# A change to a kernel

A Trainium2 kernel in Tile. Each change is traced through the code before it is run; then its result is given, and at the end why.

## The inputs

From the reference program:

~~~python
D_MODEL = 1024
BATCH = 1
SEQ = 512
DEPTH = 1
CHUNK = 64
N_ATTN_HEADS = 8
HEAD_DIM = 64
D_ATTN = N_ATTN_HEADS * HEAD_DIM
D_LRU = D_MODEL - D_ATTN
N_LRU_BLOCKS = 8
LRU_BLOCK = D_LRU // N_LRU_BLOCKS
CONV_WIDTH = 4
LRU_C = 8.0
N_IDX_HEADS = 8
IDX_DIM = 64
TOPK_MAX = 256
Q_BLOCK = 128
NUM_BUCKETS = 32
MAX_DISTANCE = 128
D_FF = 2816
N_MOD = 9
EPS = 1e-6
SPLIT_SIZES = (D_ATTN, D_ATTN, D_ATTN, N_IDX_HEADS * IDX_DIM, IDX_DIM, N_IDX_HEADS, D_LRU, D_LRU)
D_IN = sum(SPLIT_SIZES)
kernel_name = "hymba_dsa_rglru_macaron_block"
_drawn_inputs = setup_inputs
def setup_inputs(seed: int = 0) -> dict:
    key = jax.random.key(seed)
    ks = jax.random.split(key, 40)
    f32 = jnp.float32
    def nrm(k, shape, scale):
        return jax.random.normal(k, shape, f32) * scale
    def gain(k, shape):
        return 1.0 + 0.1 * jax.random.normal(k, shape, f32)
    L, D = DEPTH, D_MODEL
    a0 = jax.random.uniform(ks[20], (L, D_LRU), f32, 0.9, 0.999)
    a_base = a0 ** (1.0 / LRU_C)
    lru_lambda = jnp.log(a_base) - jnp.log1p(-a_base)
    return {
        "x": nrm(ks[0], (BATCH, SEQ, D), 1.0),
        "c": nrm(ks[1], (BATCH, D), 1.0),
        "w_ada": nrm(ks[2], (L, D, N_MOD * D), 0.5 * D ** -0.5),
        "b_ada": nrm(ks[3], (L, N_MOD * D), 0.02),
        "ffn1_pre_g": gain(ks[4], (L, D)),
        "ffn1_post_g": gain(ks[5], (L, D)),
        "ffn1_w_gate": nrm(ks[6], (L, D, D_FF), D ** -0.5),
        "ffn1_w_up": nrm(ks[7], (L, D, D_FF), D ** -0.5),
        "ffn1_w_down": nrm(ks[8], (L, D_FF, D), D_FF ** -0.5),
        "mix_pre_g": gain(ks[9], (L, D)),
        "mix_post_g": gain(ks[10], (L, D)),
        "w_in": nrm(ks[11], (L, D, D_IN), D ** -0.5),
        "rel_bias": nrm(ks[12], (NUM_BUCKETS, N_ATTN_HEADS), 0.5),
        "lru_conv_w": nrm(ks[13], (L, CONV_WIDTH, D_LRU), CONV_WIDTH ** -0.5),
        "lru_conv_b": nrm(ks[14], (L, D_LRU), 0.02),
        "lru_w_a": nrm(ks[15], (L, N_LRU_BLOCKS, LRU_BLOCK, LRU_BLOCK), LRU_BLOCK ** -0.5),
        "lru_b_a": nrm(ks[16], (L, D_LRU), 0.02),
        "lru_w_i": nrm(ks[17], (L, N_LRU_BLOCKS, LRU_BLOCK, LRU_BLOCK), LRU_BLOCK ** -0.5),
        "lru_b_i": nrm(ks[18], (L, D_LRU), 0.02),
        "lru_lambda": lru_lambda,
        "attn_out_g": gain(ks[21], (L, D_ATTN)),
        "lru_out_g": gain(ks[22], (L, D_LRU)),
        "w_out": nrm(ks[23], (L, D, D), D ** -0.5),
        "ffn2_pre_g": gain(ks[24], (L, D)),
        "ffn2_post_g": gain(ks[25], (L, D)),
        "ffn2_w_gate": nrm(ks[26], (L, D, D_FF), D ** -0.5),
        "ffn2_w_up": nrm(ks[27], (L, D, D_FF), D ** -0.5),
        "ffn2_w_down": nrm(ks[28], (L, D_FF, D), D_FF ** -0.5),
    }
def setup_inputs(seed=0):
    import zlib
    import numpy as np
    out = dict(_drawn_inputs(seed))
    spreads = {}
    factors = {'ffn1_post_g': 2.82,
     'lru_conv_b': 4.772,
     'lru_b_a': 64.0,
     'lru_b_i': 64.0,
     'attn_out_g': 2.692,
     'ffn2_pre_g': 2.874,
     'ffn2_post_g': 3.955,
     'lru_w_a': 3.559,
     'lru_out_g': 4.956}
    for name, (base, spread) in spreads.items():
        noise = np.random.default_rng([zlib.crc32(name.encode()), seed]).standard_normal(out[name].shape)
        drawn = base * np.exp(spread * noise) if base else spread * noise
        out[name] = __import__('jax').numpy.asarray(drawn.astype(out[name].dtype))
    for name, factor in factors.items():
        out[name] = (out[name] * factor).astype(out[name].dtype)
    return out
~~~

## The kernel

This version passes the check below. Parts that the changes do not touch are left out, as marked.

~~~python
import concourse.bass as bass
from concourse import mybir
# ... lines 3 to 8 stand in the diff
PSUM = bass.MemoryType.PSUM
P = 128
S = 512
D = 1024
ND = D // P
FF = 2816
THIRDS = ((0, 7), (7, 14), (14, 22))
NH = 8
TOPK = 128
EPS = 1e-6
NEG = -3.0e38
MASKED = -1.0e30
RAW = 3
RING = 6
AHEAD = 4
NSTART = 3
NHALF = 10
COLS = {}
_at = 0
for _name, _n in (("c", 8), ("b_ada", 72), ("g1pre", 8), ("g1post", 8), ("gmpre", 8), ("gmpost", 8),
                  ("g2pre", 8), ("g2post", 8), ("gattn", 4), ("glru", 4), ("convw", 16), ("convb", 4),
                  ("b_a", 4), ("b_i", 4), ("lam", 4)):
# ... lines 31 to 37 stand in the diff
    def __init__(self, src, shape, lo):
        self.src, self.shape, self.lo_eng = src, shape, lo
        self.uses = 0
        self.raw = self.hi = self.lo = None
class Item:
    def __init__(self, us, fn, load=None):
        self.us, self.fn, self.load = us, fn, load
        if load is not None:
            load.uses += 1
class Blocks:
    def __init__(self, tiles):
        self.tiles = tiles
    def __getitem__(self, k):
        return self.tiles[k // 4][:, k % 4]
    def pair(self, e, tok=FULL):
        return self.tiles[e // 2][:, 2 * (e % 2):2 * (e % 2) + 2, tok]
def two(ap):
    return ap.unsqueeze(1).to_broadcast([P, 2, ap.shape[1]])
class Build:
    def __init__(self, tc, pools, ins, out):
        self.tc, self.nc = tc, tc.nc
        (self.const, self.blkp, self.ring, self.work, self.small, self.psum, self.dram) = pools
        self.i = ins
        self.out = out
        self.items = []
# ... lines 63 to 74 stand in the diff
        return self.work.tile([P, 2, 256], F32, name=name, tag="w2")
    def bank(self, tag):
        return self.psum.tile([P, S], F32, name=tag, tag=tag, bufs={"mm": 4, "wo": 2, "aux": 2}[tag])
# ... lines 78 to 80 left out
    def aux(self):
        return self.bank("aux")
    def col(self, name, k=0, n=1):
        a = COLS[name] + k
        return self.cols[:, a:a + n]
    def add_bg(self, gen, rate=1.0, first=False):
        self.bg.append([gen, 0.0, rate, first])
        return gen
    def step(self, e):
        if e[3]:
            with self.tc.high_priority():
                return next(e[0])
        return next(e[0])
# ... lines 94 to 102 left out
    def drain(self, gen):
        for e in list(self.bg):
            if e[0] is gen:
                try:
                    while True:
# ... lines 108 to 113 stand in the diff
    def feed_dma(self):
        while self.nd < len(self.order) and self.waiting < RAW:
            l = self.order[self.nd]
            l.raw = self.ring.tile([P] + list(l.shape), F32, name="raw", tag="raw", bufs=RAW)
# ... lines 118 to 120 left out
    def split(self, l):
        nc = self.nc
        l.hi = self.ring.tile([P] + list(l.shape), F32R, name="hi", tag="hi", bufs=RING)
        l.lo = self.ring.tile([P] + list(l.shape), F32R, name="lo", tag="lo", bufs=RING)
        nc.scalar.activation(l.hi, l.raw, AF.Copy)
        eng = nc.gpsimd if l.lo_eng == "pool" else nc.vector
        eng.tensor_tensor(l.lo, l.raw, l.hi.bitcast(F32), op=ALU.subtract)
# ... lines 128 to 135 left out
    def run(self):
# ... lines 137 to 142 left out
        done = 0
        for it in self.items:
            if it.load is None:
                it.fn()
            else:
                done = max(done, pos[id(it.load)])
# ... lines 149 to 153 left out
            self.tick(it.us)
    def add(self, us, fn, load=None):
        self.items.append(Item(us, fn, load))
# ... lines 157 to 162 stand in the diff
                    loads[k] = make(k)
                def fn(l, k=k, half=half):
# ... lines 165 to 171 stand in the diff
        for q, kt in enumerate(kts):
# ... lines 173 to 198 stand in the diff
            nc.tensor.transpose(pb[:, c * P:(c + 1) * P], s3[:, c:c + 1].to_broadcast([P, P]), self.ident)
        r = self.w2("rf") if n == 4 else self.small.tile([P, 256], F32, name="r", tag="r", bufs=2)
        nc.scalar.activation(r[:, :n * P], pb[:, :n * P], AF.Copy)
        res.append(r)
        yield 0.6
# ... lines 204 to 209 left out
        nc.gpsimd.tensor_scalar(h32, u, gamma, 0.0 if beta is None else beta, op0=ALU.mult, op1=ALU.add)
    def make_h(self, x, r, hi, lo, gamma, beta, eng=None):
# ... lines 212 to 215 left out
        nc.vector.tensor_tensor(lo, h32, hi.bitcast(F32), op=ALU.subtract)
# ... lines 217 to 222 left out
        nc.vector.tensor_tensor(lo, h32, hi.bitcast(F32), op=ALU.subtract)
    def square_pair(self, st, src, eng):
        nc = self.nc
        first = "sum" not in st
        sq = self.sum_tile() if first else self.w2p("sq")
# ... lines 228 to 231 left out
            eng.tensor_tensor(st["sum"], st["sum"], sq, op=ALU.add)
    def sum_tile(self):
        return self.small.tile([P, 2, 256], F32, name="ssum", tag="ssum", bufs=3)
    def square_one(self, st, k, src, eng):
        nc = self.nc
        if k == 0:
            st["sum"] = self.sum_tile()
        part = st["sum"][:, k % 2]
        if k < 2:
            nc.scalar.activation(part, src, AF.Square)
        else:
# ... lines 243 to 258 stand in the diff
                for j in range(2):
                    nc.gpsimd.tensor_scalar(z[:, j], t[:, j], a[:, 2 * e + j:2 * e + j + 1], 0.0, op0=ALU.mult, op1=ALU.add)
                nc.gpsimd.tensor_tensor(x, x, z, op=ALU.add)
# ... lines 262 to 267 left out
            if hs is None:
                nc.sync.dma_start(self.out[:, 2 * e:2 * e + 2, tok], x)
            else:
                self.square_pair(st2, x, nc.vector)
# ... lines 272 to 281 stand in the diff
            yield 1.3
    def mod_chain(self, w, acc, k0, n):
        nc = self.nc
        for k in range(n):
# ... lines 286 to 288 left out
            else:
                nc.vector.scalar_tensor_tensor(acc, w[:, k], ck, acc, op0=ALU.mult, op1=ALU.add)
    def mod_task(self):
        nc = self.nc
        ng = 14
# ... lines 294 to 300 stand in the diff
        yield 3.0
        acc = {}
        for g in range(ng + 1):
# ... lines 304 to 317 left out
        pt = self.aux()
# ... lines 319 to 333 left out
    def m(self, j):
        return self.modc[:, 8 * j:8 * j + 8]
    def start(self):
# ... lines 337 to 340 left out
        w0 = [None] * ND
        groups = ((0,), (1,), (2, 3), (4, 5), (6, 7))
# ... lines 343 to 354 stand in the diff
            w0[k] = Load(self.i["w0"][k], (6, P), "pool")
            w0[k].raw = self.ring.tile([P, 6, P], F32, name="raw", tag="raw", bufs=RAW)
            nc.sync.dma_start(w0[k].raw, w0[k].src)
# ... lines 358 to 364 stand in the diff
        fetch_w(0)
        fetch(1)
# ... lines 367 to 369 left out
        self.eps = c.tile([P, 1], F32, name="eps")
        nc.vector.memset(self.eps, EPS)
        self.modc = c.tile([P, 72], F32, name="modc")
        self.cs = c.tile([P, 8], F32, name="cs")
# ... lines 374 to 380 stand in the diff
            k, n = g[0], 256 * len(g)
            accs[k] = self.small.tile([P, 512], F32, name="macc", tag="macc", bufs=2)
            step = 8 // len(wa[k])
            for e, w in enumerate(wa[k]):
                self.mod_chain(w, accs[k][:, :n], e * step, step)
        for d in range(ND):
            sq = self.w2("sq")
            nc.scalar.activation(sq, self.X[d], AF.Square)
            if d == 0:
                total = sq
            else:
                nc.vector.tensor_tensor(total, total, sq, op=ALU.add)
        res = []
        for _ in self.rstd_steps(total.unsqueeze(1), 1, 4, D, res):
# ... lines 395 to 437 left out
    def first_product(self, ps, l, j, k):
        hi, lo = self.h
# ... lines 440 to 443 left out
    def act_tile(self, f, pg, pu, tok):
# ... lines 445 to 448 left out
        nc.vector.tensor_tensor(a[:, :n], pu[:, :n], sg[:, :n], op=ALU.mult)
        hi, lo = self.act[0][f][:, tok], self.act[1][f][:, tok]
        nc.scalar.activation(hi, a[:, :n], AF.Copy)
        nc.vector.tensor_tensor(lo, a[:, :n], hi.bitcast(F32), op=ALU.subtract)
# ... lines 453 to 464 stand in the diff
                    new_act(f0)
                    ps = self.mm()
                    self.product(ps, l, self.h, FULL, range(8))
                    state[j] = ps
# ... lines 469 to 471 left out
            for j in range(2):
                lo = "pool" if first and f0 == 0 and j else "dve"
                self.add(5.2, one(j), Load(gu[f - (NSTART if first else 0), j], (8, P), lo))
        def gate_up_half(k):
            f, j = divmod(k, 2)
            def fn(l, half, tok):
                new_act(0)
                ps = self.mm()
                self.product(ps[:, :256], l, self.h, tok, range(8))
                state[f, j, half] = ps
                if (f, 1 - j, half) in state:
                    self.act_tile(f, state[f, 0, half], state[f, 1, half], tok)
            return fn
        def down(t, d, nf):
            def fn(l):
                ps = self.mm()
# ... lines 488 to 494 stand in the diff
            self.add(0.65 * nf, fn, Load(downs[t][d], (nf, P), "dve"))
        for t, (f0, f1) in enumerate(THIRDS):
            nf = f1 - f0
            fs = range(f0, f1)
            if t == 0 and first:
                def st():
                    new_act(0)
                    self.start()
                    self.add_bg(self.mod_task(), 0.75)
# ... lines 504 to 511 stand in the diff
            if t < 2:
                for d in range(ND):
                    down(t, d, nf)
            else:
# ... lines 516 to 546 stand in the diff
                self.tick(50.0)
        self.add(0.0, fn)
class Mixer:
    def __init__(self, b):
        self.b, self.nc = b, b.nc
    def plan(self):
# ... lines 553 to 559 left out
        def load(n, lo="pool"):
            return Load(win[index[n]], (8, P), lo)
        early = [("k", 0), ("k", 1), ("k", 2), ("k", 3), ("q", 0)] + names[:5]
        def half_piece(n):
            def fn(l, half, tok):
                if n == early[0] and half == 0:
                    self.setup()
                ps = b.mm()
# ... lines 568 to 582 stand in the diff
                if j == 0:
                    vb.extend(b.bank("mm") for _ in range(4))
                for t in range(4):
                    tk = slice(t * P, (t + 1) * P)
                    for q in range(2):
                        kt = 2 * j + q
                        nc.tensor.matmul(vb[t], b.h[0][kt][:, tk], l.hi[:, q], start=(kt == 0), stop=False)
# ... lines 590 to 622 stand in the diff
        self.nid = c.tile([P, P], BF16, name="nid")
# ... lines 624 to 639 stand in the diff
        kind, j = n
        if kind == "qi":
            nc.scalar.activation(self.qi[:, j, tok], ps, AF.Copy)
            if half and j == 0:
                self.index_task_ = b.add_bg(self.index_task(), 2.0)
        elif kind == "kw":
            if half == 0:
                self.widx = b.w2("widx")
            nc.scalar.activation(self.widx[0:8, tok], ps[0:8], AF.Copy)
            nc.scalar.activation(self.kidx[64:128, tok], ps[64:128], AF.Copy)
# ... lines 650 to 656 stand in the diff
            nc.scalar.activation(self.gl[j], ps, AF.Copy)
            if j == 0:
                self.lru_task_ = b.add_bg(self.lru_task(), 0.8)
        elif kind == "k":
            nc.scalar.activation(self.k[:, j, tok], ps, AF.Copy)
        elif kind == "q":
            nc.scalar.activation(self.q[:, j, tok], ps, AF.Copy, scale=0.125)
# ... lines 664 to 671 stand in the diff
        nc.scalar.activation(t[2], t[1], AF.Exp)
        nc.vector.tensor_scalar(t[1], t[2], 2.0, None, op0=ALU.add)
        nc.vector.reciprocal(t[3], t[1])
        nc.vector.tensor_tensor(t[1], t[2], t[3], op=ALU.mult)
        nc.vector.tensor_tensor(t[2], t[1], t[1], op=ALU.mult)
        yield 1.0
        n = 9
        nc.vector.memset(t[3], 1.0 / (2 * n + 1))
        for k in range(n - 1, -1, -1):
            nc.vector.tensor_tensor(t[4], t[3], t[2], op=ALU.mult)
            nc.vector.tensor_scalar(t[3], t[4], 1.0 / (2 * k + 1), None, op0=ALU.add)
            if k % 3 == 0:
                yield 0.5
        nc.vector.tensor_tensor(t[4], t[3], t[1], op=ALU.mult)
        nc.vector.tensor_scalar(t[0], t[0], 0.0, None, op0=ALU.max)
        nc.vector.scalar_tensor_tensor(t[3], t[4], 2.0, t[0], op0=ALU.mult, op1=ALU.add)
        nc.vector.tensor_scalar(self.c4, t[3], 4.0, None, op0=ALU.mult)
        nc.vector.tensor_scalar(self.nc4, t[3], -4.0, None, op0=ALU.mult)
        nc.vector.tensor_scalar(self.bgate, b.col("b_a", 0, 8), 0.5, None, op0=ALU.mult)
# ... lines 691 to 697 stand in the diff
        yield 2.0
        for q in range(2):
            pt = b.aux()
# ... lines 701 to 710 left out
    def index_task(self):
        b, nc = self.b, self.nc
        yield 1.5
        pt = b.aux()
        for i in range(4):
# ... lines 716 to 824 stand in the diff
            nc.vector.reciprocal(rs, sm)
            nc.gpsimd.tensor_scalar(lg, lg, rs, 0.0, op0=ALU.mult, op1=ALU.add)
            self.soft[u, e] = lg
    def turned(self, u):
# ... lines 829 to 831 left out
        for e in range(2):
            lg = self.soft.pop((u, e))
# ... lines 834 to 836 left out
            pt = b.w2("pt")
# ... lines 838 to 845 left out
        ps = b.aux()
# ... lines 847 to 853 left out
    def attention_step(self, s):
        b = self.b
        with b.tc.high_priority():
# ... lines 857 to 860 left out
                if s >= 1 and s + 1 < len(UNITS):
                    self.load_bias(s + 1)
# ... lines 863 to 872 stand in the diff
        tok = HALVES[half]
        st, res = {}, []
# ... lines 875 to 885 stand in the diff
            tc.tile_pool(name="ring", bufs=1) as ring, tc.tile_pool(name="work", bufs=6) as work, \
            tc.tile_pool(name="small", bufs=4) as small, tc.tile_pool(name="psum", bufs=1, space=PSUM) as psum, \
            tc.tile_pool(name="dram", bufs=1, space=bass.MemoryType.DRAM) as dram, \
# ... lines 889 to 912 left out
    wa = a["w_ada"][0]
    first = wa[:, :2048].reshape(8, P, 2, 8, P)
# ... lines 915 to 918 left out
        gu = np.stack([tiles(a[f"ffn{w}_w_gate"][0]), tiles(a[f"ffn{w}_w_up"][0])], axis=1)
# ... lines 920 to 928 left out
    qi, ki, wx = wi[:, 1536:2048], wi[:, 2048:2112], wi[:, 2112:2120]
    xl, gl = wi[:, 2120:2632], wi[:, 2632:3144]
    kw = np.concatenate([wx, np.zeros((D, 56), np.float32), ki], axis=1)
    xg = np.stack([tiles(xl), tiles(gl)], axis=1).reshape(8, P, 8, P)
    o["win"] = np.concatenate([tiles(qi), tiles(kw), xg, tiles(k), tiles(q)], axis=0)
    o["wv"] = v.reshape(4, 2, P, S).transpose(0, 2, 1, 3)
    o["wout"] = tiles(a["w_out"][0])
    lw = np.zeros((P, 8, P), np.float32)
    for which, name in enumerate(("lru_w_a", "lru_w_i")):
# ... lines 938 to 951 left out
    nf = np.maximum(n, 1).astype(np.float32)
# ... lines 953 to 973 left out
~~~

## The check

Each version is built for the chip and then run in the instruction-level simulator with its race detector on. The run must end, and the outputs must be finite and agree with the reference within bounds. A version can fail by a data race, a semaphore race, a deadlock, NaN or inf, wrong values, a read of memory that it has not written, or a refusal by the build. The simulator fills memory that was never written with NaN and refuses most reads of bytes that still belong to an earlier tile. Tile gives a tile its slot at its first write; tiles of one tag take their slots in the order in which the code first writes them, while other ready work may be reordered; a deadlock over slots is found when the kernel is built.

## Change 1, to the kernel above

~~~diff
--- before.py
+++ after.py
@@ -3,6 +3,7 @@
 F32 = mybir.dt.float32
 F32R = mybir.dt.float32r
 BF16 = mybir.dt.bfloat16
+I32 = mybir.dt.int32
 AF = mybir.ActivationFunctionType
 ALU = mybir.AluOpType
 AX = mybir.AxisListType
@@ -31,7 +32,7 @@
     COLS[_name] = _at
     _at += _n
 NCOLS = _at
-SLOTS = {"X": 2, "h": 4, "act": 4, "Y": 2, "wa": 2}
+XS, HS, AS, YS, WS = ("x0", "x1"), ("h0", "h1", "h2", "h3"), ("a0", "a1", "a2", "a3"), ("y0", "y1"), ("w0", "w1")
 HALVES = (slice(0, 256), slice(256, 512))
 FULL = slice(0, 512)
 class Load:
@@ -63,12 +64,13 @@
         self.bg = []
         self.pending = {}
         self.turn = 0
-    def blk(self, name, tag, dtype=F32, shape=(P, 4, S)):
-        return self.blkp.tile(list(shape), dtype, name=name, tag=tag, bufs=SLOTS[tag])
-    def big(self, name, tag, dtype=F32):
-        return Blocks([self.blk(f"{name}{j}", tag, dtype) for j in range(2)])
-    def split_pair(self, name, tag):
-        return (self.big(name + "hi", tag, F32R), self.big(name + "lo", tag, F32R))
+        self.mixed = False
+    def blk(self, name, slot, dtype=F32, shape=(P, 4, S)):
+        return self.blkp.tile(list(shape), dtype, name=name, tag=slot, bufs=1)
+    def big(self, name, slots, dtype=F32):
+        return Blocks([self.blk(f"{name}{j}", slots[j], dtype) for j in range(2)])
+    def split_pair(self, name, slots):
+        return (self.big(name + "hi", slots[:2], F32R), self.big(name + "lo", slots[2:], F32R))
     def w2(self, name):
         return self.work.tile([P, S], F32, name=name, tag="w2")
     def w2p(self, name):
@@ -108,6 +110,11 @@
                         self.step(e)
                 except StopIteration:
                     self.bg.remove(e)
+    def drain_until(self, gen, done):
+        for e in list(self.bg):
+            if e[0] is gen:
+                while not done():
+                    self.step(e)
     def need(self, key):
         for g in self.pending.pop(key, []):
             self.drain(g)
@@ -157,6 +164,7 @@
     def halves(self, make, fns, us, key=None):
         n = len(fns)
         loads = [make(k) for k in range(n)]
+        items = ([], [])
         for half in range(2):
             for k in range(n) if half == 0 else range(n - 1, -1, -1):
                 if half and n - 1 - k >= RING - 1:
@@ -165,7 +173,8 @@
                     if key is not None:
                         self.need((key, half))
                     fns[k](l, half, HALVES[half])
-                self.add(us, fn, loads[k])
+                items[half].append(Item(us, fn, loads[k]))
+        return items
     def product(self, ps, l, x, tok, kts):
         xh, xl = x
         n = len(kts)
@@ -173,26 +182,32 @@
             self.nc.tensor.matmul(ps, l.hi[:, kt], xh[kt][:, tok], start=(q == 0), stop=False)
             self.nc.tensor.matmul(ps, l.hi[:, kt], xl[kt][:, tok], start=False, stop=False)
             self.nc.tensor.matmul(ps, l.lo[:, kt], xh[kt][:, tok], start=False, stop=(q == n - 1))
-    def rstd_steps(self, ssum, e, n, width, res):
+    def rstd_steps(self, ssum, e, n, width, res, vector=False):
         nc = self.nc
         pt = self.aux()
         for j in range(e):
             for c in range(n):
                 o = (j * n + c) * P
                 nc.tensor.transpose(pt[:, o:o + P], ssum[:, j, c * P:(c + 1) * P], self.ident)
-        s = self.small.tile([P, 4], F32, name="s", tag="s4")
+        s, s3 = [self.small.tile([P, 4], F32, name="s", tag="s4")[:, :n] for _ in range(2)]
         if e == 1:
-            nc.vector.tensor_reduce(s[:, :n], pt[:, :n * P].rearrange("p (c k) -> p c k", k=P), axis=AX.X, op=ALU.add)
+            nc.vector.tensor_reduce(s, pt[:, :n * P].rearrange("p (c k) -> p c k", k=P), axis=AX.X, op=ALU.add)
         else:
-            nc.vector.tensor_reduce(s[:, :n], pt[:, :e * n * P].rearrange("p (e c k) -> p c e k", e=e, k=P), axis=AX.XY,
-                                    op=ALU.add)
-        yield from self.rstd_spread(s, n, width, res)
-    def rstd_spread(self, s, n, width, res):
-        nc = self.nc
-        s2 = self.small.tile([P, 4], F32, name="s2", tag="s4")
-        nc.scalar.activation(s2[:, :n], s[:, :n], AF.Sqrt, bias=self.eps, scale=1.0 / width)
-        s3 = self.small.tile([P, 4], F32, name="s3", tag="s4")
-        nc.vector.reciprocal(s3[:, :n], s2[:, :n])
+            nc.vector.tensor_reduce(s, pt[:, :e * n * P].rearrange("p (e c k) -> p c e k", e=e, k=P), axis=AX.XY, op=ALU.add)
+        if vector:
+            t, m = [self.small.tile([P, 4], F32, name="s", tag="s4")[:, :n] for _ in range(2)]
+            nc.vector.tensor_scalar(s, s, 1.0 / width, EPS, op0=ALU.mult, op1=ALU.add)
+            nc.vector.tensor_scalar(m.bitcast(I32), s.bitcast(I32), 1, None, op0=ALU.logical_shift_right)
+            nc.vector.tensor_scalar(s3.bitcast(I32), m.bitcast(I32), -1.0, 1597463174.0, op0=ALU.mult, op1=ALU.add)
+            nc.vector.tensor_scalar(s, s, -0.5, None, op0=ALU.mult)
+            for _ in range(4):
+                nc.vector.tensor_tensor(t, s3, s3, op=ALU.mult)
+                nc.vector.tensor_tensor(t, t, s, op=ALU.mult)
+                nc.vector.scalar_tensor_tensor(s3, t, 1.5, s3, op0=ALU.add, op1=ALU.mult)
+        else:
+            s2 = self.small.tile([P, 4], F32, name="s", tag="s4")[:, :n]
+            nc.scalar.activation(s2, s, AF.Sqrt, bias=self.eps, scale=1.0 / width)
+            nc.vector.reciprocal(s3, s2)
         yield 1.8
         pb = self.aux()
         for c in range(n):
@@ -243,16 +258,16 @@
             sq = self.w2("sq")
             nc.scalar.activation(sq[:, :256], src, AF.Square)
             eng.tensor_tensor(part, part, sq[:, :256], op=ALU.add)
-    def boundary(self, half, st, a, gamma, beta, hs):
+    def boundary(self, half, st, ypair, a, gamma, beta, hs, mixer):
         nc = self.nc
         tok = HALVES[half]
         yield 0.8
         res = []
-        yield from self.rstd_steps(st["sum"], 2, 2, D, res)
+        yield from self.rstd_steps(st["sum"], 2, 2, D, res, mixer)
         r = res[0]
         st2 = {}
         for e in range(4):
-            x, y = self.X.pair(e, tok), self.Y.pair(e, tok)
+            x, y = self.X.pair(e, tok), ypair(e)
             if hs is None and half and e == 3:
                 t, z = self.w2p("t"), self.w2p("z")
                 nc.gpsimd.tensor_tensor(t, y, two(r), op=ALU.mult)
@@ -272,10 +287,16 @@
             yield 2.0
         if hs is None:
             return
+        if not mixer:
+            for j in range(2):
+                nc.gpsimd.dma_start(self.xd[:, 4 * j:4 * j + 4, tok], self.X.tiles[j][:, :, tok])
         yield 0.8
         res = []
-        yield from self.rstd_steps(st2["sum"], 2, 2, D, res)
+        yield from self.rstd_steps(st2["sum"], 2, 2, D, res, mixer)
         r = res[0]
+        while mixer and not self.mixed:
+            yield 1.0
+        self.h = hs = hs()
         for e in range(4):
             self.make_h_pair(self.X.pair(e, tok), r, hs[0].pair(e, tok), hs[1].pair(e, tok),
                              gamma[:, 2 * e:2 * e + 2], beta[:, 2 * e:2 * e + 2])
@@ -294,7 +315,7 @@
         ws = {}
         def fetch(g):
             if g < ng:
-                ws[g] = [self.blk("wa", "wa", shape=(P, 4, 512)) for _ in range(2)]
+                ws[g] = [self.blk("wa", WS[e], shape=(P, 4, 512)) for e in range(2)]
                 for e in range(2):
                     nc.sync.dma_start(ws[g][e], self.i["wa1"][g, e])
         fetch(0)
@@ -343,12 +364,12 @@
         wa = {}
         def fetch(k):
             if k < 2:
-                wa[k] = [self.blk("wa", "act", shape=(P, 8, 256))]
+                wa[k] = [self.blk("wa", AS[k], shape=(P, 8, 256))]
                 for e in range(2):
                     nc.sync.dma_start(wa[k][0][:, 4 * e:4 * e + 4], self.i["wa0"][k][:, 4 * e:4 * e + 4])
             else:
                 g = groups.index((k, k + 1)) - 2
-                wa[k] = [self.blk("wa", ("act", "Y", "wa")[g], shape=(P, 4, 512)) for _ in range(2)]
+                wa[k] = [self.blk("wa", (AS[2:], YS, WS)[g][e], shape=(P, 4, 512)) for e in range(2)]
                 for e in range(2):
                     nc.sync.dma_start(wa[k][e], self.i["wa2"][g, e])
         def fetch_w(k):
@@ -358,7 +379,8 @@
             self.waiting += 1
         self.ident = c.tile([P, P], F32, name="ident")
         nc.sync.dma_start(self.ident, self.i["ident"])
-        self.X = self.big("X", "X")
+        self.X = self.big("X", XS)
+        self.xd = self.dram.tile([P, ND, S], F32, name="xd")
         for q in range(ND):
             nc.sync.dma_start(self.X[q], self.i["x"][:, q])
         fetch(0)
@@ -374,7 +396,7 @@
         nc.scalar.activation(self.cs, self.col("c", 0, 8), AF.Silu)
         warm = c.tile([P, 1], F32, name="warm")
         nc.scalar.activation(warm, self.cs[:, 0:1], AF.Sqrt, scale=0.0, bias=self.eps)
-        self.h = self.split_pair("h", "h")
+        self.h = self.split_pair("h", HS)
         hi, lo = self.h
         accs = {}
         def chain(g):
@@ -453,12 +475,12 @@
     def ffn(self, w, a, gamma, beta, first):
         nc = self.nc
         gu, downs = self.i["gu" + w], [self.i[f"dn{w}{t}"] for t in range(3)]
-        tag = "act" if first else "h"
+        slots = AS if first else HS
         state = {}
         def new_act(f):
             if state.get("third") != f:
                 state["third"] = f
-                self.act = self.split_pair("a", tag)
+                self.act = self.split_pair("a", slots)
         def gate_up(f, f0):
             def one(j):
                 def fn(l):
@@ -488,7 +510,7 @@
                 self.product(ps, l, self.act, FULL, range(nf))
                 if t == 0:
                     if d == 0:
-                        self.Y = self.big("Y", "Y")
+                        self.Y = self.big("Y", YS)
                     nc.scalar.activation(self.Y[d], ps, AF.Copy)
                 else:
                     nc.vector.tensor_tensor(self.Y[d], self.Y[d], ps, op=ALU.add)
@@ -504,8 +526,9 @@
                 self.add(3.0, st)
                 fs = range(NSTART, f1)
             elif t == 0:
-                self.halves(lambda k: Load(gu[k // 2, k % 2], (8, P), ("dve", "pool")[k % 2]),
-                            [gate_up_half(k) for k in range(NHALF)], 2.6, "h")
+                first_half, second_half = self.halves(lambda k: Load(gu[k // 2, k % 2], (8, P), ("dve", "pool")[k % 2]),
+                                                      [gate_up_half(k) for k in range(NHALF)], 2.6, "h")
+                self.items += first_half + second_half
                 fs = range(NHALF // 2, f1)
             for f in fs:
                 gate_up(f, f0)
@@ -516,31 +539,33 @@
                 def evac(ps, d, k, half, tok, st):
                     nc.vector.tensor_tensor(self.Y[d][:, tok], self.Y[d][:, tok], ps[:, :256], op=ALU.add)
                     self.square_one(st, k, self.Y[d][:, tok], nc.vector if k >= 6 else nc.gpsimd)
-                self.last_products(lambda d: Load(downs[2][d], (nf, P), ("dve", "pool")[d % 2]), lambda: self.act, range(nf),
-                                   0.325 * nf, evac, a, gamma, beta, "h" if first else None)
-    def last_products(self, load, x, kts, us, evac, a, gamma, beta, tag, key=None, bank=None):
+                def y(half):
+                    return lambda e: self.Y.pair(e, HALVES[half])
+                first_half, second_half = self.last_products(
+                    lambda d: Load(downs[2][d], (nf, P), ("dve", "pool")[d % 2]), lambda: self.act, (range(nf),) * 2,
+                    0.325 * nf, evac, y, a, gamma, beta, HS if first else None)
+                self.items += first_half + second_half
+    def last_products(self, load, x, kts, us, evac, y, a, gamma, beta, slots, key=None, bank=None):
         state = {}
         def piece(d):
             def fn(l, half, tok):
                 st = state.setdefault(half, {"n": 0})
                 ps = self.bank(bank) if bank else self.mm()
-                self.product(ps[:, :256], l, x(), tok, kts)
+                self.product(ps[:, :256], l, x(), tok, kts[half])
                 evac(ps, d, st["n"], half, tok, st)
                 st["n"] += 1
                 if st["n"] == ND:
-                    if tag is None:
-                        self.add_bg(self.boundary(half, st, a(), None, None, None), first=True)
+                    if slots is None:
+                        self.add_bg(self.boundary(half, st, y(half), a(), None, None, None, False), first=True)
                         return
-                    if half == 0:
-                        state["h"] = self.split_pair("h", tag)
-                    g = self.boundary(half, st, a(), gamma(), beta(), state["h"])
+                    def hs():
+                        if "h" not in state:
+                            state["h"] = self.split_pair("h", slots)
+                        return state["h"]
+                    g = self.boundary(half, st, y(half), a(), gamma(), beta(), hs, key is not None)
                     self.pending["h", half] = [self.add_bg(g, first=True)]
-                    if half:
-                        self.h = state["h"]
-                    else:
-                        self.h_next = state["h"]
             return fn
-        self.halves(load, [piece(d) for d in range(ND)], us, key)
+        return self.halves(load, [piece(d) for d in range(ND)], us, key)
     def finish(self):
         def fn():
             while self.bg:
@@ -568,15 +593,17 @@
                 b.product(ps[:, :256], l, b.h, tok, range(8))
                 self.evac(n, ps[:, :256], half, tok)
             return fn
-        b.halves(lambda k: load(early[k], ("dve", "pool")[k % 2]), [half_piece(n) for n in early], 2.6, "h")
+        first_half, second_half = b.halves(lambda k: load(early[k], ("dve", "pool")[k % 2]),
+                                           [half_piece(n) for n in early], 2.6, "h")
+        b.items += first_half + second_half
         def whole(n, bank=None):
             def fn(l):
                 ps = b.bank(bank) if bank else b.mm()
                 b.product(ps, l, b.h, FULL, range(8))
                 self.evac(n, ps, 1, FULL)
             b.add(5.2, fn, load(n))
-        for j in (1, 2, 3):
-            whole(("q", j))
+        for n in MIDDLE:
+            whole(n, "wo" if n[0] in "xg" else None)
         vb = []
         def value_piece(j):
             def fn(l):
@@ -590,33 +617,44 @@
                         nc.tensor.matmul(vb[t], b.h[1][kt][:, tk], l.hi[:, q], start=False, stop=False)
                         nc.tensor.matmul(vb[t], b.h[0][kt][:, tk], l.lo[:, q], start=False, stop=(kt == 7))
                 if j == 3:
-                    self.v = b.blk("v", "wa")
+                    self.v = b.blk("v", "y0")
                     for t in range(4):
                         nc.scalar.activation(self.v[:, t], vb[t], AF.Copy)
             b.add(5.2, fn, Load(wv[j], (2, S), "pool"))
         for j in range(4):
             value_piece(j)
+        def evac(ps, d, k, half, tok, st):
+            if k == 0:
+                self.y[half] = b.blk("yh", ("a0", "a2")[half], shape=(P, ND, 256))
+                if half == 0:
+                    b.X = b.big("X", ("x0", "a3"))
+                    for hf in range(2):
+                        for q in range(2):
+                            nc.gpsimd.dma_start(b.X.tiles[q][:, :, HALVES[hf]], b.xd[:, 4 * q:4 * q + 4, HALVES[hf]])
+            nc.scalar.activation(self.y[half][:, d], ps[:, :256], AF.Copy)
+            b.square_one(st, k, ps[:, :256], nc.vector if k >= 6 else nc.gpsimd)
+        self.y = {}
+        def y(half):
+            return lambda e: self.y[half][:, 2 * e:2 * e + 2]
+        first_half, second_half = b.last_products(
+            lambda d: Load(b.i["wout"][d], (8, P), ("dve", "pool")[d % 2]), lambda: self.mg,
+            ((0, 1, 2, 3, 4, 5, 6, 7), (4, 5, 6, 7, 0, 1, 2, 3)), 2.6, evac, y,
+            lambda: b.m(5), lambda: b.m(7), lambda: b.m(6), ("w0", "a1", "w1", "x1"), key="mg", bank="wo")
         b.add(0.0, self.attention_start)
-        rest = [(kind, j) for j in range(4) for kind in ("x", "g")]
         for s in range(len(UNITS) + 2):
             def fn(s=s):
                 self.attention_step(s)
             b.add(1.0 + 0.6 * (UNITS[min(s, len(UNITS) - 1)][0] + 1), fn)
-            if s < len(rest):
-                whole(rest[s], "wo")
+            if s < len(LATE):
+                whole(LATE[s], "wo")
+            if s >= 10:
+                b.items.append(first_half.pop(0))
         b.add(0.0, self.attention_end)
-        def evac(ps, d, k, half, tok, st):
-            if half == 0 and k == 0:
-                b.Y = b.big("Y", "Y")
-            nc.scalar.activation(b.Y[d][:, tok], ps[:, :256], AF.Copy)
-            b.square_one(st, k, ps[:, :256], nc.vector if k >= 6 else nc.gpsimd)
-        b.last_products(lambda d: Load(b.i["wout"][d], (8, P), ("dve", "pool")[d % 2]), lambda: self.mg,
-                        (4, 5, 6, 7, 0, 1, 2, 3), 2.6, evac,
-                        lambda: b.m(5), lambda: b.m(7), lambda: b.m(6), "act", key="mg", bank="wo")
+        b.items += second_half
     def setup(self):
         b, nc = self.b, self.nc
         c = b.const
-        self.qi = b.blk("qi", "wa")
+        self.qi = b.blk("qi", "w0")
         self.wcol = c.tile([P, 4, 8], F32, name="wcol")
         self.wblk = c.tile([P, 8, P], F32, name="wblk")
         nc.gpsimd.dma_start(self.wblk, b.i["lruw"])
@@ -624,16 +662,17 @@
         nc.gpsimd.dma_start(self.nid, b.i["nident"])
         self.eq = [c.tile([P, P * (i + 1)], BF16, name=f"eq{i}") for i in range(4)]
         nc.gpsimd.dma_start(self.eq[0], b.i["mask0"])
-        sc, self.wk = [b.blk(n, "act", shape=(P, 2048)) for n in ("sc", "wk")]
-        self.sc, self.kidx, self.spare = sc[:, :1152], sc[:, 1152:1664], sc[:, 2047:2048]
+        idx = b.blk("idx", "a0", shape=(P, 2048))
+        self.sc = {1: idx[:, 0:256], 2: idx[:, 512:896], 3: idx[:, 0:512]}
+        self.wk, self.kidx = idx[:, 1024:1536], idx[:, 1536:2048]
         self.c4 = c.tile([P, 4], F32, name="c4")
         self.nc4 = c.tile([P, 4], F32, name="nc4")
         self.bgate = c.tile([P, 8], F32, name="bgate")
-        self.after = nc.vector.memset(self.spare, 0.0).ins
-        self.k = b.blk("k", "Y")
-        self.q = b.blk("q", "Y")
+        self.topped = 0
+        self.k = b.blk("k", "w1")
+        self.q = b.blk("q", "a2")
         self.xl, self.gl = {}, {}
-        b.add_bg(self.lam_task(), 0.2)
+        self.mg = None
         b.add_bg(self.bias_task(), 0.2)
     def evac(self, n, ps, half, tok):
         b, nc = self.b, self.nc
@@ -650,7 +689,9 @@
             if half:
                 nc.gpsimd.dma_start(self.kidx[0:64], self.kidx[64:128])
         elif kind == "x":
-            self.xl[j] = b.blk("arena", "act")
+            if j == 0:
+                b.add_bg(self.lam_task(), 0.2)
+            self.xl[j] = b.blk("arena", ("x0", "x1", "a3", "x0")[j])
             nc.scalar.activation(self.xl[j][:, 0], ps, AF.Copy)
         elif kind == "g":
             self.gl[j] = self.xl[j][:, 1]
@@ -664,8 +705,7 @@
     def lam_task(self):
         b, nc = self.b, self.nc
         lam = b.const.tile([P, 4], F32, name="lamc")
-        with b.tc.issue_after(self.after):
-            nc.vector.tensor_copy(lam, b.col("lam", 0, 4))
+        nc.vector.tensor_copy(lam, b.col("lam", 0, 4))
         t = [b.const.tile([P, 4], F32, name=f"lt{k}") for k in range(5)]
         nc.vector.tensor_scalar(t[0], lam, -1.0, None, op0=ALU.mult)
         nc.vector.tensor_tensor(t[1], t[0], lam, op=ALU.min)
@@ -691,7 +731,7 @@
         yield 0.5
     def bias_task(self):
         b, nc = self.b, self.nc
-        t5 = b.blk("t5", "act", shape=(P, 2048))
+        t5 = b.blk("t5", "y0", shape=(P, 2048))
         oh, rb, tv = t5[0:32, 0:640], t5[0:32, 640:648], t5[0:8, 704:1344]
         nc.gpsimd.dma_start(oh, b.i["onehot"])
         nc.gpsimd.dma_start(rb, b.i["rel"])
@@ -716,109 +756,130 @@
             nc.tensor.transpose(pt[:, i * 8:(i + 1) * 8], self.widx[0:8, i * P:(i + 1) * P], b.ident[0:8, 0:8])
         nc.vector.tensor_scalar(self.wcol, pt[:, :32].rearrange("p (i h) -> p i h", h=8), 8.0 ** -0.5, None, op0=ALU.mult)
         yield 1.5
-        off = {1: 0, 2: 256, 3: 640}
-        for i in (1, 2, 3):
-            n = P * (i + 1)
-            sc, wk = self.sc[:, off[i]:off[i] + n], self.wk[:, off[i]:off[i] + n]
-            for h in range(NH):
-                rows = slice(64 * (h % 2), 64 * (h % 2) + 64)
-                ps = b.aux()
-                nc.tensor.matmul(ps[:, :n], self.qi[rows, h // 2, i * P:(i + 1) * P], self.kidx[rows, :n],
-                                 start=True, stop=True)
-                rl = b.w2("rl")
-                nc.scalar.activation(rl[:, :n], ps[:, :n], AF.Relu, scale=0.125)
-                w = self.wcol[:, i, h:h + 1]
-                if h == 0:
-                    nc.vector.tensor_scalar(sc, rl[:, :n], w, None, op0=ALU.mult)
+        yield from self.scores(1)
+        yield from self.scores(2)
+        yield from self.top(1)
+        yield from self.scores(3)
+        yield from self.top(2)
+        yield from self.top(3)
+    def scores(self, i):
+        b, nc = self.b, self.nc
+        n = P * (i + 1)
+        sc = self.sc[i]
+        for h in range(NH):
+            rows = slice(64 * (h % 2), 64 * (h % 2) + 64)
+            ps = b.aux()
+            nc.tensor.matmul(ps[:, :n], self.qi[rows, h // 2, i * P:(i + 1) * P], self.kidx[rows, :n], start=True, stop=True)
+            rl = b.w2("rl")
+            nc.scalar.activation(rl[:, :n], ps[:, :n], AF.Relu, scale=0.125)
+            w = self.wcol[:, i, h:h + 1]
+            if h == 0:
+                nc.vector.tensor_scalar(sc, rl[:, :n], w, None, op0=ALU.mult)
+            else:
+                nc.vector.scalar_tensor_tensor(sc, rl[:, :n], w, sc, op0=ALU.mult, op1=ALU.add)
+            yield 0.4 + n / 512.0
+        nc.vector.memset(sc[0:64, n - 64:n], NEG)
+    def top(self, i):
+        b, nc = self.b, self.nc
+        n = P * (i + 1)
+        sc, wk = self.sc[i], self.wk[:, :n]
+        for rnd in range(TOPK // 8):
+            m8 = b.small.tile([P, 8], F32, name="m8", tag="m8", bufs=4)
+            src = sc if rnd == 0 else wk
+            nc.vector.max(out=m8, in_=src)
+            nc.vector.match_replace(out=wk, in_to_replace=m8, in_values=src, imm_value=NEG)
+            yield 0.2 + 1.2 * n / 512.0
+        nc.vector.tensor_tensor(self.eq[i], wk, sc, op=ALU.is_equal)
+        self.topped = i
+        yield 0.6
+    def lru_task(self):
+        b, nc = self.b, self.nc
+        self.lru = b.blk("lru", "w0")
+        total = b.small.tile([P, S], F32, name="lsum", tag="lsum", bufs=1)
+        for pair in range(2):
+            js = (2 * pair, 2 * pair + 1)
+            for j in js:
+                while j not in self.gl:
+                    yield 2.0
+                yield from self.gates(j)
+            for j in js:
+                x = self.xl[j][:, 0]
+                nc.scalar.activation(x, x, AF.Sqrt)
+            for j in js:
+                x, g, a, ri = (self.xl[j][:, q] for q in range(4))
+                nc.vector.scalar_tensor_tensor(ri, ri, 0.5, x, op0=ALU.mult, op1=ALU.mult)
+                nc.vector.tensor_tensor_scan(x, a, ri, 0.0, op0=ALU.mult, op1=ALU.add)
+                nc.vector.scalar_tensor_tensor(self.lru[:, j], x, 0.5, g, op0=ALU.mult, op1=ALU.mult)
+                if j == 0:
+                    nc.scalar.activation(total, self.lru[:, j], AF.Square)
                 else:
-                    nc.vector.scalar_tensor_tensor(sc, rl[:, :n], w, sc, op0=ALU.mult, op1=ALU.add)
-                yield 0.4 + n / 512.0
-            nc.vector.memset(sc[0:64, n - 64:n], NEG)
-            cost = 0.2 + 1.2 * n / 512.0
-            for rnd in range(TOPK // 8):
-                m8 = b.small.tile([P, 8], F32, name="m8", tag="m8", bufs=4)
-                src = sc if rnd == 0 else wk
-                nc.vector.max(out=m8, in_=src)
-                nc.vector.match_replace(out=wk, in_to_replace=m8, in_values=src, imm_value=NEG)
-                yield cost
-            nc.vector.tensor_tensor(self.eq[i], wk, sc, op=ALU.is_equal)
-            yield 0.6
-    def lru_task(self):
-        b, nc = self.b, self.nc
-        self.lru = b.blk("lru", "wa")
-        total = None
-        for j in range(4):
-            while j not in self.gl:
-                yield 2.0
-            ar = self.xl[j]
-            x, g, xc, ri = (ar[:, q] for q in range(4))
-            nc.vector.tensor_scalar(xc, x, b.col("convw", 12 + j), b.col("convb", j), op0=ALU.mult, op1=ALU.add)
-            for t in range(1, 4):
-                nc.vector.scalar_tensor_tensor(xc[:, t:], x[:, :S - t], b.col("convw", 4 * (3 - t) + j), xc[:, t:],
-                                               op0=ALU.mult, op1=ALU.add)
-            yield 3.0
-            for which, dst in ((0, x), (1, ri)):
-                ps = b.aux()
-                nc.tensor.matmul(ps, self.wblk[:, 2 * j + which], xc, start=True, stop=True)
-                nc.scalar.activation(dst, ps, AF.Tanh, scale=0.5, bias=self.bgate[:, 4 * which + j:4 * which + j + 1])
-                yield 1.0
-            c4, nc4 = self.c4[:, j:j + 1], self.nc4[:, j:j + 1]
-            a, th, a2, g3 = b.w2("a"), b.w2("th"), b.w2("a2"), b.w2("g3")
-            nc.scalar.activation(a, x, AF.Exp, scale=nc4, bias=nc4)
-            nc.scalar.activation(th, x, AF.Tanh, scale=c4, bias=c4)
-            nc.scalar.activation(a2, a, AF.Square)
-            nc.vector.scalar_tensor_tensor(th, a2, 1.0, th, op0=ALU.add, op1=ALU.mult)
-            nc.vector.scalar_tensor_tensor(ri, ri, 1.0, xc, op0=ALU.add, op1=ALU.mult)
-            nc.scalar.activation(g3, g, AF.Square)
-            nc.vector.tensor_scalar(g3, g3, 0.044715, 1.0, op0=ALU.mult, op1=ALU.add)
-            nc.vector.tensor_tensor(g3, g3, g, op=ALU.mult)
-            nc.scalar.activation(g3, g3, AF.Tanh, scale=0.7978845608028654)
-            nc.scalar.activation(th, th, AF.Sqrt)
-            yield 4.0
-            nc.vector.scalar_tensor_tensor(ri, ri, 0.5, th, op0=ALU.mult, op1=ALU.mult)
-            nc.vector.tensor_tensor_scan(x, a, ri, 0.0, op0=ALU.mult, op1=ALU.add)
-            nc.vector.scalar_tensor_tensor(g, g3, 1.0, g, op0=ALU.add, op1=ALU.mult)
-            nc.vector.scalar_tensor_tensor(self.lru[:, j], x, 0.5, g, op0=ALU.mult, op1=ALU.mult)
-            if j == 0:
-                total = b.small.tile([P, S], F32, name="lsum", tag="lsum", bufs=1)
-                nc.scalar.activation(total, self.lru[:, j], AF.Square)
-            else:
-                sq = b.w2("sq")
-                nc.scalar.activation(sq, self.lru[:, j], AF.Square)
-                nc.vector.tensor_tensor(total, total, sq, op=ALU.add)
-            yield 3.0
+                    sq = b.w2("sq")
+                    nc.scalar.activation(sq, self.lru[:, j], AF.Square)
+                    nc.vector.tensor_tensor(total, total, sq, op=ALU.add)
+                yield 3.0
         res = []
-        yield from b.rstd_steps(total.unsqueeze(1), 1, 4, 512, res)
+        yield from b.rstd_steps(total.unsqueeze(1), 1, 4, 512, res, True)
+        while self.mg is None:
+            yield 1.0
         for j in range(4):
             b.make_h(self.lru[:, j], res[0], self.mg[0][4 + j], self.mg[1][4 + j], b.col("glru", j), None)
             yield 1.5
+    def gates(self, j):
+        b, nc = self.b, self.nc
+        x, g, xc, ri = (self.xl[j][:, q] for q in range(4))
+        nc.vector.tensor_scalar(xc, x, b.col("convw", 12 + j), b.col("convb", j), op0=ALU.mult, op1=ALU.add)
+        for t in range(1, 4):
+            nc.vector.scalar_tensor_tensor(xc[:, t:], x[:, :S - t], b.col("convw", 4 * (3 - t) + j), xc[:, t:],
+                                           op0=ALU.mult, op1=ALU.add)
+        yield 3.0
+        for which, dst in ((0, x), (1, ri)):
+            ps = b.aux()
+            nc.tensor.matmul(ps, self.wblk[:, 2 * j + which], xc, start=True, stop=True)
+            nc.scalar.activation(dst, ps, AF.Tanh, scale=0.5, bias=self.bgate[:, 4 * which + j:4 * which + j + 1])
+            yield 1.0
+        nc.vector.scalar_tensor_tensor(ri, ri, 1.0, xc, op0=ALU.add, op1=ALU.mult)
+        c4, nc4 = self.c4[:, j:j + 1], self.nc4[:, j:j + 1]
+        th, a2, g3 = b.w2("th"), b.w2("a2"), b.w2("g3")
+        nc.scalar.activation(xc, x, AF.Exp, scale=nc4, bias=nc4)
+        nc.scalar.activation(th, x, AF.Tanh, scale=c4, bias=c4)
+        nc.scalar.activation(a2, xc, AF.Square)
+        nc.vector.scalar_tensor_tensor(x, a2, 1.0, th, op0=ALU.add, op1=ALU.mult)
+        nc.scalar.activation(g3, g, AF.Square)
+        nc.vector.tensor_scalar(g3, g3, 0.044715, 1.0, op0=ALU.mult, op1=ALU.add)
+        nc.vector.tensor_tensor(g3, g3, g, op=ALU.mult)
+        nc.scalar.activation(g3, g3, AF.Tanh, scale=0.7978845608028654)
+        nc.vector.scalar_tensor_tensor(g, g3, 1.0, g, op0=ALU.add, op1=ALU.mult)
+        yield 4.0
     def attention_start(self):
-        b, nc = self.b, self.nc
-        b.drain(self.index_task_)
-        self.mg = b.split_pair("m", "h")
-        self.at = b.blk("at", "act")
-        self.lgs = b.blk("lgs", "act")
-        self.bring = b.blk("bring", "act")
-        self.soft, self.tr = {}, {}
+        b = self.b
+        both = b.blk("l0", "a1", shape=(P, 8, 256))
+        self.lgs, self.bring = both[:, 0:4], both[:, 4:8]
+        self.at = b.blk("at", "y1")
+        self.soft, self.tr, self.place = {}, {}, {}
         self.load_bias(0)
         self.load_bias(1)
     def load_bias(self, u):
         i, g = UNITS[u]
         n = P * (i + 1)
+        if u == 8:
+            self.lgs, self.bring = self.b.blk("lgs", "x1"), self.b.blk("bring", "a1")
+        self.place[u] = self.lgs, self.bring
         self.nc.sync.dma_start(self.bring[:, 2 * (u % 2):2 * (u % 2) + 2, :n],
                                self.skew[2 * g:2 * g + 2, :, S - n:].rearrange("h p j -> p h j"))
     def logits(self, u):
         b, nc = self.b, self.nc
         i, g = UNITS[u]
         n = P * (i + 1)
+        b.drain_until(self.index_task_, lambda: self.topped >= i)
+        lgs, bring = self.place[u]
         for e in range(2):
             rows = slice(64 * e, 64 * e + 64)
             ps = b.bank("mm")
             nc.tensor.matmul(ps[:, :n], self.q[rows, g, i * P:(i + 1) * P], self.k[rows, g, :n], start=True, stop=False)
             nc.tensor.matmul(ps[:, :n], self.nid, self.eq[i], start=False, stop=True)
-            lg = self.lgs[:, 2 * (u % 2) + e, :n]
+            lg = lgs[:, 2 * (u % 2) + e, :n]
             mx, nm, sm, rs = [b.small.tile([P, 1], F32, name="mx", tag="mx", bufs=12) for _ in range(4)]
-            nc.vector.tensor_tensor_reduce(lg, ps[:, :n], self.bring[:, 2 * (u % 2) + e, :n], 1.0, NEG,
+            nc.vector.tensor_tensor_reduce(lg, ps[:, :n], bring[:, 2 * (u % 2) + e, :n], 1.0, NEG,
                                            ALU.add, ALU.max, mx)
             nc.vector.tensor_scalar(nm, mx, -1.0, None, op0=ALU.mult)
             nc.scalar.activation(lg, lg, AF.Exp, bias=nm, accum_out=sm)
@@ -863,10 +924,11 @@
             if s >= 2:
                 self.values(s - 2)
         if s - 2 == 7:
-            self.norm_a = b.add_bg(self.attn_norm(0), first=True)
+            self.mg = b.split_pair("m", HS)
+            b.pending["mg", 0] = [self.lru_task_, b.add_bg(self.attn_norm(0), first=True)]
     def attention_end(self):
         b = self.b
-        b.pending["mg", 0] = [self.lru_task_, self.norm_a]
+        b.mixed = True
         b.pending["mg", 1] = [b.add_bg(self.attn_norm(1), first=True)]
     def attn_norm(self, half):
         b, nc = self.b, self.nc
@@ -875,11 +937,13 @@
         for e in range(2):
             b.square_pair(st, self.at[:, 2 * e:2 * e + 2, tok], nc.vector)
         yield 1.5
-        yield from b.rstd_steps(st["sum"], 2, 2, 512, res)
+        yield from b.rstd_steps(st["sum"], 2, 2, 512, res, True)
         for e in range(2):
             b.make_h_pair(self.at[:, 2 * e:2 * e + 2, tok], res[0], self.mg[0].pair(e, tok), self.mg[1].pair(e, tok),
                           b.col("gattn", 2 * e, 2), None)
             yield 1.3
+MIDDLE = [("x", 0), ("g", 0), ("x", 1), ("g", 1), ("q", 1), ("x", 2), ("g", 2), ("q", 2), ("q", 3), ("x", 3)]
+LATE = [("g", 3)]
 UNITS = [(i, g) for i in range(4) for g in range(4)]
 def hybrid_block(tc, ins, out):
     with tc.tile_pool(name="const", bufs=1) as const, tc.tile_pool(name="blk", bufs=1) as blkp, \
~~~

### Trace

1. The diff in order.
 - `I32` is added. `SLOTS` gives way to one-slot tags x0-1, h0-3, a0-3, y0-1, w0-1, and `blk` uses `bufs=1`.
 - `mixed` and `drain_until` are added. `halves` and `last_products` return item lists.
 - `rstd_steps` gains a Vector path on tag `s4`.
 - `boundary` takes `ypair`, takes `hs` as a call, saves X to DRAM `xd`, and waits for `mixed`.
 - `wa`, X, h, act and Y move to named tags.
 - x/g pieces move to `MIDDLE` with bank `wo`. The output projection interleaves from s=10. `yh` goes to a0/a2, X reloads into x0/a3, and the mixer h takes w0,a1,w1,x1.
 - `idx` holds sc, wk and kidx in a0. k is in w1, q in a2, t5 and v in y0, and `at` in y1.
 - `lam_task` moves from `setup` to the evac of x0.
 - The index task is split into `scores` and `top`. The LRU runs in pairs. `lgs`/`bring` share a1, then split at unit 8.

2. Item counts. `for s in range(len(UNITS) + 2)` gives 18 steps, and s=10..17 pops eight pieces of `first_half`. The list holds ND=8, so it empties exactly. `pending["mg", 0]` is set at s=9, before the first pop at s=10.

3. Does `lru_task` spin forever on `while self.mg is None`? Its only drain is `need(("mg",0))` at s=10, and `self.mg` is set at s=9. The last gl comes from `LATE` at s=0. It ends.

4. Index packing. sc1 is 0:256, sc2 512:896, sc3 0:512, wk 1024:1536, kidx 1536:2048. sc3 overwrites sc1, but `scores(3)` comes after `top(1)` in code, so Tile orders the overwrite behind those reads. sc2 is disjoint from sc3. `drain_until` returns once `self.topped = i` is set, before the final yield, so no StopIteration escapes.

5. Slots by tag.
 - x0: X, arena0, arena3, new X. x1: X, arena1, lgs, h. a1: wa, act, l0, bring, h. w0: wa, qi, lru, h. y0: wa, Y, t5, v, Y.
 - Could lru in w0 wait on qi while an earlier-written `sq` of tag w2 blocks an `rl` of `scores(3)`? That needs the LRU scan emitted before `scores(3)`. The index yields through `scores(3)` total about 3+7.2+9.2+13.4+11.2 = 44 at rate 2.0, or 22 us. The LRU first has two gates of 9 at rate 0.8. By the rates no cycle forms.
 - `bring` at unit 8 waits for l0, whose last users are unit 7's steps. Those do not need `bring` 8.

6. X in DRAM. `xd[:, 4j:4j+4, tok]` is written for both halves after the boundary's updates. The reload covers two halves by two tiles. All bytes exist, and Tile tracks the DRAM tile.

7. Vector rstd. Tag `s4` has four slots. First writes run s, m, s3, t. m is dead once s3 is formed, so t can take m's place and three slots suffice beside another chain's s3. The seed is finite and four Newton steps converge: `t = s3*s3*(-x/2)`, then `(t+1.5)*s3`. Every operand is in SBUF except the reduce's single PSUM input.

8. The moved `lam_task`: who writes `c4`, `nc4` and `bgate` before `gates` reads them?
 - Writers: the block ending `nc.vector.tensor_scalar(self.bgate, b.col("b_a", 0, 8), 0.5, ...)`, after `yield 1.0` and `yield 0.5` at k=6, 3 and 0. So 2.5 units must be paid before the fifth step writes them. The rate is 0.2.
 - Readers: `nc.scalar.activation(dst, ps, AF.Tanh, scale=0.5, bias=self.bgate[...])` after `yield 3.0`, at rate 0.8, and `scale=nc4` after 5.0 units.

9. Count it by hand. The body of `tick` is left out; `add_bg` stores a zero credit and a rate, taken here as credit of us times rate.
 - x0 item, tick 5.2: lam has 1.04, covering step 1 (cost 1.0) and starting step 2 (k=8..6).
 - g0 item: its evac adds `lru_task`, then tick 5.2. lam totals 2.08, which is short of 2.5, so step 5 is not reached. LRU gets 4.16: its first step emits the convolution (cost 3.0), leaving 1.16, and the next emits the matmul and the Tanh that reads `bgate`.
 - x1 item: lam totals 3.12 and only now writes `c4`, `nc4` and `bgate`.

10. Does anything else close the gap? `lru_task` opens with `while j not in self.gl`, which j=0 passes because `self.gl[j]` is set just before the task is added. No drain or need of lam appears between them. Before the change lam began in `setup`, some fifty microseconds ahead. Under a common scaling of all credits by f, lam has 2.08f by the end of g0's tick against the 2.5 it needs, and in later ticks the LRU's 3.0 at 4.16f a tick is reached sooner than lam's 2.5 at 1.04f, so lam is later for any f up to about 1.2. One step per task per tick also puts the LRU's second step before lam's fifth.

11. Consequence. In code order, `bgate` is read before any write to that const tile. Tile derives a read-after-write only from an earlier write, so the later write is at best ordered behind the read. The bias bytes are unwritten at the Tanh; the check counts that as a read of memory never written.

12. Weighing. Slot order, index packing, X reload and rsqrt close. The `bgate` read in step 8 follows from the printed rates, with only `tick`'s unseen body as a doubt. The forecast is a read of `bgate` before its write, met early in the LRU's first gates.

Verdict before the run: it reads memory that it has not written, or goes out of bounds (chance of passing: 30 in 100).

### Result

The version read memory that it had not written, or went out of bounds.

~~~text
RuntimeError: Attempt to read data for sbuf tensor bgate_3237 (id: 452) accessed memory that's uninitialized
~~~

## Trying a fix

Step 9 of the trace found this: `bgate`, named by the message, is read by the Tanh in `gates(0)` before `lam_task` writes it. The same gap threatens `c4` and `nc4`. A repair must issue the last writes of `lam_task` before `gates(0)` emits its first read; finishing it before the LRU is added does that, and the item that evacuates g0 is one place, where a drain runs outside the credit loop.

~~~diff
--- before.py
+++ after.py
@@ -691,5 +691,5 @@
         elif kind == "x":
             if j == 0:
-                b.add_bg(self.lam_task(), 0.2)
+                self.lam_task_ = b.add_bg(self.lam_task(), 0.2)
             self.xl[j] = b.blk("arena", ("x0", "x1", "a3", "x0")[j])
             nc.scalar.activation(self.xl[j][:, 0], ps, AF.Copy)
@@ -698,4 +698,5 @@
             nc.scalar.activation(self.gl[j], ps, AF.Copy)
             if j == 0:
+                b.drain(self.lam_task_)
                 self.lru_task_ = b.add_bg(self.lru_task(), 0.8)
         elif kind == "k":
~~~

`MIDDLE` puts x0 before g0, so `lam_task_` exists when g0 drains it, and all three const tiles are written before the first gate is emitted. The drain adds no tile and touches only const tiles; if the task has already ended, `drain` finds nothing. What remains is a fault hidden behind the first: slot order among the arenas, `idx` and `yh`, or the integer seed of the Vector rstd. None is visible by count, so passing is likelier than not. Chance of passing: 70 in 100.

The patched version passed the check.

The pass confirms that the three const tiles are written before the LRU reads them. It does not prove each drained tile's need singly: by the count of step 9, `c4` and `nc4` are written in the tick of x1, and the LRU's 5.0 units before `scale=nc4` are also paid in that tick, so for those two tiles the order without the drain rests on the unseen body of `tick`. The patched version was not run on a chip. The patch cures the fault. It gives up spreading the rest of `lam_task` over later ticks. Starting the task in `setup` again is another place, but that takes back a part of the change and relies on credit.

## Why change 1 failed

The rule, from the code and the message, is that Tile orders a read behind a write only if the code has issued that write earlier, so the generator must reach its last write before `gates` emits the first read. In the old kernel the early start in `setup` protected these lines. Without the repair a chip would be harmed too: ScalarE applies the bias as an operand, so whatever bytes lay there would enter the gate.

The trace in hindsight. The forecast before the run was right. Steps 8 and 9 decided it: the totals 1.04, 2.08, 4.16 and 3.12 recount correctly from ticks of 5.2. The message settles the doubt of step 12 about the order, though steps 9 and 10 rested on a guess at `tick`, whose body is left out. The same holds for the rate argument of step 5 on lru in w0; the patched version's pass shows no deadlock in its own order.

Step 7 holds: s, s3, m and t are four tiles of tag `s4`, but a slot is given at the first write, and t is first written after the last read of m. Step 10's "some fifty microseconds ahead" fits the 20 half pieces of 2.6, 52 in all, from `setup` to the x0 piece in the new order. In the old kernel three q and four value pieces of 5.2 came as well, 88.4 in all between `setup` and `attention_start`, so lam's lead over the LRU was larger still.

To carry over. When a change starts a background generator later, or starts a reader of its tiles earlier, add up the yields and rates before its last write and before the first read of each tile it sets up, and look for a drain that forces the write to be issued first.
